# A change to a kernel

A Trainium2 kernel in Tile for eight cores. Each change is traced through the code before it is run; then its result is given, and at the end why.

## The inputs

From the reference program:

~~~python
D_MODEL = 1024
BATCH = 1
SEQ = 1024
DEPTH = 1
MEM_LEN = 256
RMS_EPS = 1e-6
SB_HEADS = 16
SB_HEAD_DIM = 64
SB_WIDTH = SB_HEADS * SB_HEAD_DIM
SB_BLOCK = 128
SSM_EXPAND = 2
SSM_INNER = SSM_EXPAND * D_MODEL
SSM_HEAD_DIM = 64
SSM_HEADS = SSM_INNER // SSM_HEAD_DIM
SSM_GROUPS = 4
SSM_STATE = 128
SSM_CONV = 4
SSM_CHUNK = 128
SSM_CONV_DIM = SSM_INNER + 2 * SSM_GROUPS * SSM_STATE
XA_HEADS = 4
XA_HEAD_DIM = D_MODEL // XA_HEADS
FFN_HIDDEN = ((8 * D_MODEL + 767) // 768) * 256
IN_SIZES = (SB_WIDTH, SB_WIDTH, SB_WIDTH, SSM_INNER, SSM_CONV_DIM, SSM_HEADS, D_MODEL, D_MODEL)
IN_WIDTH = 3 * SB_WIDTH + SSM_INNER + SSM_CONV_DIM + SSM_HEADS + 2 * D_MODEL
kernel_name = "hybrid_stickbreak_ssd_gated_block"
~~~

The reference program's inputs, by name, type and shape, before any split over the cores:

~~~text
x: bfloat16 [1, 1024, 1024]
mem: bfloat16 [1, 256, 1024]
g_pre_mix: bfloat16 [1, 1024]
w_in: bfloat16 [1, 1024, 10272]
conv_w: bfloat16 [1, 4, 3072]
conv_b: bfloat16 [1, 3072]
dt_bias: bfloat16 [1, 32]
a_log: bfloat16 [1, 32]
d_skip: bfloat16 [1, 32]
g_ssm_norm: bfloat16 [1, 2048]
w_br_att: bfloat16 [1, 1024, 1024]
w_br_ssm: bfloat16 [1, 2048, 1024]
w_mix_out: bfloat16 [1, 1024, 1024]
g_post_mix: bfloat16 [1, 1024]
g_pre_xa: bfloat16 [1, 1024]
g_mem: bfloat16 [1, 1024]
w_xq: bfloat16 [1, 1024, 1024]
w_xkv: bfloat16 [1, 1024, 2048]
w_xo: bfloat16 [1, 1024, 1024]
g_post_xa: bfloat16 [1, 1024]
g_pre_ffn: bfloat16 [1, 1024]
w_gu: bfloat16 [1, 1024, 5632]
w_down: bfloat16 [1, 2816, 1024]
g_post_ffn: bfloat16 [1, 1024]
~~~

## The kernel

This version passes the check below. Parts that the changes do not touch are left out, as marked.

~~~python
from concourse import mybir
import concourse.bass as bass
from concourse.libnrt import PhysicalAddress
from concourse.replica_groups import get_dma_mask_from_physical, logical_to_physical_core_id
from contextlib import ExitStack
BF = mybir.dt.bfloat16
HF = mybir.dt.float16
F32 = mybir.dt.float32
AF = mybir.ActivationFunctionType
ALU = mybir.AluOpType
AX = mybir.AxisListType
GROUPS = [list(range(8))]
EPS = 1e-6
def input_shard_spec():
    ax = ("core_a", "core_b", "hbm")
    return {"dt_bias": (None, ax), "a_log": (None, ax), "d_skip": (None, ax)}
def kernel(tc, ins, outs):
    nc = tc.nc
    with ExitStack() as es:
        _body(nc, tc, ins, outs, es)
def _body(nc, tc, ins, outs, es):
    A = lambda k: ins[k]
# ... lines 23 to 28 left out
    def big(dt=F32, name="big"):
        return ps.tile([128, 1024], dt, name=name, tag="big", bufs=2)
    def mm(dt=F32, name="mm"):
        return ps.tile([128, 512], dt, name=name, tag="mm", bufs=3)
    def wide(name, dt=HF):
        return ps.tile([128, 1024], dt, name=name, tag="mm", bufs=3)
    def wtile(shape, dt=BF, name="w"):
        return wp.tile(shape, dt, name=name, tag="w")
    def kxn(ap2d):
        return ap2d.rearrange("(k p) c -> p k c", p=128)
    def const(shape, dt, name):
        return cst.tile(shape, dt, name=name)
    def after(inst, prior):
        tc.add_manual_dep(inst.ins, prior.ins.name, mybir.DependencyInfo(mybir.DependencyClass.NoSync, mybir.DependencyReason.DATA), reason="order")
    def wait_for(inst, prior):
        tc.add_manual_dep(inst.ins, prior.ins.name, mybir.DependencyInfo(mybir.DependencyClass.Sync, mybir.DependencyReason.DATA), reason="order")
    dma = nc.sync.dma_start
# ... lines 46 to 48 left out
    dma(out=xh[0][:, 1, :], in_=xsrc[0, :, 1, :])
    dma(out=xh[0][:, 2:4, :], in_=xsrc[0, :, 2:4, :])
    rowa = const([128, 128], BF, "rowa")
    dve.memset(rowa[:], 0.0)
    dma(out=rowa[0:8, :], in_=A("g_pre_mix")[0].rearrange("(r c) -> r c", c=128))
    def row_load(name, src_row, n):
        t = const([128, n], BF, name)
        dma(out=t[:], in_=src_row.to_broadcast([128, n]))
        return t
    def wcols(t, lo, n, off):
        dma(out=t[:, :, lo:lo + n], in_=kxn(w_in[0, :, bass.ds(off, n)]))
    wqk = wtile([128, 8, 256], name="wqk")
# ... lines 61 to 63 left out
        dma(out=xh[1][:, q:q + 2, :], in_=xsrc[1, :, q:q + 2, :])
# ... lines 65 to 77 left out
    ident = const([128, 128], HF, "ident")
# ... lines 79 to 83 left out
    def keep_busy(n, lhsT, tag="acc"):
        for _ in range(n):
            p = ps.tile([128, 512], F32, name="idle", tag=tag, bufs=1 if tag == "acc" else 3)
            pe.matmul(out=p[:], lhsT=lhsT, rhs=ones[:].unsqueeze(1).to_broadcast([128, 4, 128]), start=True, stop=True)
# ... lines 88 to 92 left out
    triu = const([128, 128], HF, "triu")
# ... lines 94 to 109 left out
    orecv = const([128, 8, 128], HF, "orecv")
    def exchange(out_t, in_t, kind):
        with tc.collective(replica_groups=GROUPS, shared_outs=[out_t], sems=1) as cc:
            (recv,) = cc.sems
            kw = {"repeat": "R p f -> S p R f"} if kind == "ag" else {"rearrange": "R p S f -> S p R f"}
            inc = cc.remote_dma_broadcast_einops(out_t, in_t, remote_sem=recv, **kw)
            cc.wait_inc(recv, 16, acquire=[out_t])
    pows = []
    evacs = []
    def rms_pow(pool, mean, n, name, eng=pool_e, dt_=F32):
        r = pool.tile([128, n], F32, name=name, tag="rp" + str(n), bufs=4)
        pows.append(eng.tensor_scalar(out=r[:], in0=mean, scalar1=EPS, scalar2=None, op0=ALU.add))
        r2 = pool.tile([128, n], dt_, name=name + "p", tag="rq" + str(n) + str(dt_), bufs=4)
        pows.append(pool_e.tensor_tensor(out=r2[:], in0=r[:], in1=mhalf[:, 0:n], op=ALU.pow))
        return r2
# ... lines 125 to 127 left out
    kz = mp.tile([128, 2, 1024], HF, name="kz")
    dve.memset(kz[64:128, 0, :].bitcast(F32), 0.0)
    dve.memset(kz[0:64, 1, :].bitcast(F32), 0.0)
    vz = mp.tile([128, 8, 128], HF, name="vz")
    xraw = mb.tile([128, 4, 1027], HF, name="xraw", tag="xr")
# ... lines 133 to 135 left out
    def stats(src, nm):
        sq = mp.tile([128, 1024], BF, name=f"sq{nm}", tag="wt", bufs=7)
        ss = mb.tile([128, 1], F32, name=f"ss{nm}", tag="ss", bufs=4)
        act.activation(out=sq[:], in_=src, func=AF.Square, scale=1.0 / 32, accum_out=ss[:])
        return rms_pow(mb, ss[:], 1, f"r{nm}")
    def scale_t(src, r2, nm):
        dr = mb.tile([128, 128], HF, name=f"dr{nm}", tag="dr", bufs=2)
        evacs.append(dve.tensor_scalar(out=dr[:], in0=ident[:], scalar1=r2[:, 0:1], scalar2=None, op0=ALU.mult))
        t = big(F32, "tpx")
        for k in range(8):
            pe.matmul(out=t[:, k * 128:(k + 1) * 128], lhsT=src[:, k * 128:(k + 1) * 128], rhs=dr[:], start=True, stop=True)
        return t
    def evac_t(t, dst, gcols):
        g = gcols.unsqueeze(2).to_broadcast([128, 8, 128])
        evacs.append(dve.tensor_tensor(out=dst, in0=t[:].rearrange("p (k t) -> p k t", k=8), in1=g, op=ALU.mult))
    def norm_transpose(src, nm, dst, gcols):
        evac_t(scale_t(src, stats(src, nm), nm), dst, gcols)
    qT = mp.tile([128, 1024], HF, name="qT")
    zsi = mb.tile([128, 8, 256], HF, name="zsi")
    dtr = mb.tile([128, 8, 4], F32, name="dtr")
    def proj_half(w, lo, j, name):
        p = mm(F32, name)
        for k in range(8):
            pe.matmul(out=p[:], lhsT=w[:, k, lo:lo + 128], rhs=hT[j][:, k, :], start=(k == 0), stop=(k == 7))
        return p
    xsrc_ = lambda n: xh[n // 4][:, n % 4, :]
    xdst_ = lambda n: hT[n // 4][:, :, (n % 4) * 128:(n % 4 + 1) * 128]
    def xtile(n):
        norm_transpose(xsrc_(n), f"x{n}", xdst_(n), cola[:])
    def proj_vz(c):
        j, i = c // 4, c % 4
        p = mm(F32, "pvz")
        for k in range(8):
            pe.matmul(out=p[:, 0:388], lhsT=hT[j][:, k, i * 128:(i + 1) * 128], rhs=wvz[:, k, :], start=(k == 0), stop=(k == 7))
        act.activation(out=vz[:, c, :], in_=p[:, 0:128], func=AF.Copy)
        dve.tensor_tensor(out=dtr[:, c, :], in0=p[:, 384:388], in1=dtb[:], op=ALU.add)
        act.activation(out=zsi[:, c, :], in_=p[:, 128:384], func=AF.Copy)
# ... lines 173 to 183 left out
    dma(out=memt[:], in_=mem_d[0].rearrange("(a p) c -> p a c", p=128))
# ... lines 185 to 192 left out
    for nm, n in (("g_mem", 8), ("g_pre_xa", 8), ("g_pre_ffn", 8), ("g_ssm_norm", 16), ("g_post_mix", 8), ("g_post_xa", 8)):
        dma(out=rows[r:r + n, :], in_=A(nm)[0].rearrange("(r c) -> r c", c=128))
# ... lines 195 to 199 left out
        dma(out=rows[r:r + 4, :], in_=A("conv_w")[0, :, bass.ds(seg_off[s], 128)])
# ... lines 201 to 203 left out
        dma(out=rows[r:r + 1, :], in_=A("conv_b")[0:1, bass.ds(seg_off[s], 128)])
        r += 1
    wxkv = A("w_xkv")
    dma(out=wg[:, :, 256:384], in_=kxn(wxkv[0, :, bass.ds(pid * 128, 128)]))
    dma(out=wg[:, :, 384:512], in_=kxn(wxkv[0, :, bass.ds(pid * 128 + 1024, 128)]))
    xres = const([128, 1024], BF, "xres")
    dma(out=xres[:], in_=x_d[0, bass.ds(pid * 128, 128), :])
    gpf = row_load("gpf", A("g_post_ffn")[0:1, :], 1024)
    for j in range(2):
        sl = slice(j * 512, (j + 1) * 512)
        p = proj_half(wqk, 0, j, "pq")
        act.activation(out=qT[:, sl], in_=p[:], func=AF.Copy, scale=0.125)
        if j == 0:
            xtile(4)
        p = proj_half(wqk, 128, j, "pk")
        act.activation(out=kz[0:64, 0, sl], in_=p[0:64, :], func=AF.Copy)
        act.activation(out=kz[64:128, 1, sl], in_=p[64:128, :], func=AF.Copy)
        if j == 0:
            xtile(5)
        if j == 1:
            cols = const([128, 128], F32, "cols")
            tp = mm(BF, "tprow2")
            pe.transpose(out=tp[:, 0:128], in_=rows[:], identity=identb[:])
            dve.tensor_copy(out=cols[:], in_=tp[:, 0:128])
            gcols = lambda nm: cols[:, w_rows[nm]:w_rows[nm] + 8]
            gpp = const([128, 2, 8], F32, "gpp")
            gph = const([128, 8], F32, "gph")
            pool_e.tensor_scalar(out=gph[:], in0=gcols("g_post_mix"), scalar1=0.5, scalar2=None, op0=ALU.mult)
            for q_, (a_, b_) in enumerate((("g_post_mix", "g_pre_xa"), ("g_post_xa", "g_pre_ffn"))):
                pool_e.tensor_tensor(out=gpp[:, q_, :], in0=gcols(a_), in1=gcols(b_), op=ALU.mult)
# ... lines 234 to 239 left out
    na = mb.tile([128, 4], F32, name="na")
    act.activation(out=na[:], in_=alog[:], func=AF.Exp)
    def scores(ch, b, off, out_t, stop):
        for h in range(2):
            pe.matmul(out=out_t[:, h * 512 + off:(h + 1) * 512], lhsT=kz[:, h, b * 128:(b + 1) * 128], rhs=qT[:, ch * 512 + off:(ch + 1) * 512], start=True, stop=stop)
    def view(t, off):
        return t[:].rearrange("p (h t) -> p h t", h=2)[:, :, off:512]
    def diag_mask(ap):
        return pool_e.affine_select(out=ap, in_=ap, pattern=[[0, 2], [1, 128]], compare_op=ALU.is_gt, fill=0.0, base=0, channel_multiplier=-1)
    blocks = [(ch, b, max(0, b - 4 * ch) * 128) for ch in range(2) for b in range(4 * ch + 3, -1, -1)]
    gate = mb.tile([128, 8, 2, 128], HF, name="gate", tag="gate", bufs=1)
    bcT = mb.tile([128, 2, 1024], HF, name="bcT")
    xsT = mb.tile([128, 2, 1024], HF, name="xsT")
    L, convd, dvo, softs = {}, {}, {}, []
    def pass1(ch, b, off):
        t = big(F32, "z1")
        scores(ch, b, off, t, True)
        l = mp.tile([128, 2, 512 - off], BF, name=f"L{ch}_{b}")
        softs.append(act.activation(out=l[:], in_=view(t, off), func=AF.Softplus))
        if b >= 4 * ch:
            diag_mask(l[:, :, 0:128])
        L[ch, b] = l
    def conv_half(s, j, adder=pool_e):
        p = proj_half(wx, s * 128, j, "pxr")
        dst = xraw[:, s, 3 + j * 512:515 + j * 512]
        first = []
        if (s, j) == (0, 1):
            first.append(dve.tensor_copy(out=dst, in_=p[:]))
        else:
            act.activation(out=dst, in_=p[:], func=AF.Copy)
        if j == 0:
            return
        tap, ops = [], first
        for k in range(4):
            tk = mp.tile([128, 1024], HF, name=f"tap{k}", tag="wt", bufs=7)
            td = dve.tensor_scalar(out=tk[:], in0=xraw[:, s, k:k + 1024], scalar1=cols[:, r_cw + s * 4 + k:r_cw + s * 4 + k + 1], scalar2=None, op0=ALU.mult)
            tap.append(tk)
            ops.append(td)
        ad = adder.tensor_tensor(out=tap[0][:], in0=tap[0][:], in1=tap[1][:], op=ALU.add)
        if adder is dve:
            ops.append(ad)
        ops.append(dve.tensor_tensor(out=tap[2][:], in0=tap[2][:], in1=tap[3][:], op=ALU.add))
        cv = mp.tile([128, 1024], HF, name=f"cv{s}", tag="wt", bufs=7)
        ops.append(dve.tensor_tensor(out=cv[:], in0=tap[0][:], in1=tap[2][:], op=ALU.add))
        convd[s] = cv
        dvo[s] = ops
    def conv_act(s):
        dst = bcT[:, s - 2, :] if s >= 2 else xsT[:, s, :]
        return act.activation(out=dst, in_=convd[s][:], func=AF.Silu, bias=cols[:, r_cb + s:r_cb + s + 1])
    for i, (s, j) in enumerate([(2, 0), (2, 1), (3, 0), (3, 1), (0, 0), (0, 1)]):
        pass1(*blocks[2 * i])
        pass1(*blocks[2 * i + 1])
        conv_half(s, j, dve if s == 0 else pool_e)
    dt = mb.tile([128, 8, 4], F32, name="dt")
    last_sp = act.activation(out=dt[:], in_=dtr[:], func=AF.Softplus)
    for si in softs:
        after(last_sp, si)
    conv_half(1, 0)
    conv_half(1, 1, dve)
    silus = [conv_act(2), conv_act(3), conv_act(0)]
    for q in range(2):
        silus.append(act.activation(out=zsi[:, q * 4:(q + 1) * 4, :], in_=zsi[:, q * 4:(q + 1) * 4, :], func=AF.Silu))
    xT = const([128, 8, 128], HF, "xT")
    t = ps.tile([128, 1024], BF, name="tpx", tag="acc", bufs=1)
    for k in range(8):
        pe.transpose(out=t[:, k * 128:(k + 1) * 128], in_=xres[:, k * 128:(k + 1) * 128], identity=identb[:])
    xti = act.activation(out=xT[:], in_=t[:].rearrange("p (k t) -> p k t", k=8), func=AF.Copy)
    after(xti, silus[-1])
    silus.append(conv_act(1))
    after(silus[-1], xti)
    for si in silus:
        after(si, last_sp)
    def chain(seq):
        for a, b in zip(seq[:-1], seq[1:]):
            after(b, a)
    adt = mb.tile([128, 32], HF, name="adt")
    a3 = adt[:].rearrange("p (c h) -> p c h", c=8)
    dvq = [dve.scalar_tensor_tensor(out=a3, in0=dt[:], scalar=-1.0, in1=na[:].unsqueeze(1).to_broadcast([128, 8, 4]), op0=ALU.mult, op1=ALU.mult)]
    adtm = [mb.tile([128, 8, 128], HF, name=f"adtm{q}") for q in range(4)]
    def fill_adtm(eng, q):
        return eng.tensor_tensor(out=adtm[q][:], in0=stril[:].unsqueeze(1).to_broadcast([128, 8, 128]), in1=adt[:, q * 8:(q + 1) * 8].unsqueeze(2).to_broadcast([128, 8, 128]), op=ALU.mult)
    for q in range(4):
        fill_adtm(pool_e, q)
    dvq += dvo[0]
    pac = mm(F32, "pac")
    peq = [pe.matmul(out=pac[:, 0:32], lhsT=triu[:], rhs=adt[:], start=True, stop=True)]
    peq.append(pe.matmul(out=pac[:, 32:64], lhsT=ones[:], rhs=adt[:], start=True, stop=True))
    ex = mb.tile([128, 96], F32, name="ex")
    dvq.append(dve.tensor_copy(out=ex[:, 0:64], in_=pac[:, 0:64]))
    dvq.append(dve.tensor_tensor(out=ex[:, 64:96], in0=ex[:, 32:64], in1=ex[:, 0:32], op=ALU.subtract))
    cbm = mb.tile([128, 8, 128], HF, name="cbm")
    late = []
    for q in range(2):
        pc = mm(F32, "pc")
        for i in range(4):
            c = q * 4 + i
            peq.append(pe.matmul(out=pc[:, i * 128:(i + 1) * 128], lhsT=bcT[:, 0, c * 128:(c + 1) * 128], rhs=bcT[:, 1, c * 128:(c + 1) * 128], start=True, stop=True))
        (dvq if q == 0 else late).append(dve.tensor_tensor(out=cbm[:, q * 4:(q + 1) * 4, :], in0=pc[:].rearrange("p (c t) -> p c t", c=4), in1=triu[:].unsqueeze(1).to_broadcast([128, 4, 128]), op=ALU.mult))
    kvm = mb.tile([128, 512], HF, name="kvm")
    p = mm(F32, "pkv")
    for k in range(8):
        peq.append(pe.matmul(out=p[:, 0:256], lhsT=wg[:, k, 256:384], rhs=memT[:, k, :], start=(k == 0), stop=(k == 7)))
    late.append(dve.tensor_copy(out=kvm[:, 0:256], in_=p[:, 0:256]))
    p = mm(F32, "pvm")
    for i in range(2):
        for k in range(8):
            peq.append(pe.matmul(out=p[:, i * 128:(i + 1) * 128], lhsT=memT[:, k, i * 128:(i + 1) * 128], rhs=wg[:, k, 384:512], start=(k == 0), stop=(k == 7)))
    late.append(dve.tensor_copy(out=kvm[:, 256:512], in_=p[:, 0:256]))
    exchange(kvall[:], kvm[:], "ag")
    dvq += dvo[1]
    btok = mb.tile([128, 8, 128], HF, name="btok")
    t = wide("tb")
    for c in range(8):
        peq.append(pe.transpose(out=t[:, c * 128:(c + 1) * 128], in_=bcT[:, 0, c * 128:(c + 1) * 128], identity=ident[:]))
    late.append(dve.tensor_copy(out=btok[:], in_=t[:].rearrange("p (c f) -> p c f", c=8)))
    dcol = const([128, 2], F32, "dcol")
    for h in range(2):
        after(pool_e.tensor_copy(out=dcol[h * 64:(h + 1) * 64, :], in_=dskip[h * 64:(h + 1) * 64, h:4:2]), pows[-1])
    dgD = mb.tile([128, 2, 128], HF, name="dgD")
    for s in range(2):
        after(dve.tensor_scalar(out=dgD[:, s, :], in0=ident[:], scalar1=dcol[:, s:s + 1], scalar2=None, op0=ALU.mult), evacs[-1])
    dvq += late
    expi = act.activation(out=ex[:], in_=ex[:], func=AF.Exp)
    for si in silus:
        after(expi, si)
    eac = lambda c: ex[:, c * 4:c * 4 + 4]
    edc = lambda c: ex[:, 32 + c * 4:36 + c * 4]
    dte = ex[:, 64:96]
    b4 = lambda ap: ap.unsqueeze(2).to_broadcast([128, 4, 64])
    v4 = lambda ap: ap.rearrange("p (h f) -> p h f", h=4)
    xdw = mb.tile([128, 2, 8, 256], HF, name="xdw", tag="xr")
    for s in range(2):
        t = wide("txs")
        for c in range(8):
            peq.append(pe.transpose(out=t[:, c * 128:(c + 1) * 128], in_=xsT[:, s, c * 128:(c + 1) * 128], identity=ident[:]))
        dtq = dt[:, :, 2 * s:2 * s + 2].unsqueeze(3).to_broadcast([128, 8, 2, 64])
        dvq.append(dve.tensor_tensor(out=xdw[:, 0, :, s * 128:(s + 1) * 128].rearrange("p c (h f) -> p c h f", h=2), in0=t[:].rearrange("p (c h f) -> p c h f", c=8, h=2), in1=dtq, op=ALU.mult))
    chain(dvq)
    chain(peq[:-8])
    for c in range(7):
        pool_e.tensor_tensor(out=v4(xdw[:, 1, c, :]), in0=v4(xdw[:, 0, c, :]), in1=b4(dte[:, c * 4:c * 4 + 4]), op=ALU.mult)
    y = mb.tile([128, 8, 256], HF, name="y")
    prevs = [None]
    def decay(c):
        pd = mm(F32, "pd")
        for h in range(4):
            pe.matmul(out=pd[:, h * 128:(h + 1) * 128], lhsT=adtm[c // 2][:, c % 2 * 4 + h, :], rhs=triu[:], start=True, stop=True)
        dk = mb.tile([128, 4, 128], HF, name="dk", tag="dk", bufs=2)
        di = act.activation(out=dk[:], in_=pd[:].rearrange("p (h t) -> p h t", h=4), func=AF.Exp)
        after(di, expi)
        M = mb.tile([128, 4, 128], HF, name="M", tag="M", bufs=2)
        dve.tensor_tensor(out=M[:], in0=dk[:], in1=cbm[:, c, :].unsqueeze(1).to_broadcast([128, 4, 128]), op=ALU.mult)
        return M
    def chunk(c, M):
        po = mm(F32, "po")
        for s in range(2):
            pe.matmul(out=po[:, s * 128:(s + 1) * 128], lhsT=xsT[:, s, c * 128:(c + 1) * 128], rhs=dgD[:, s, :], start=True, stop=False)
            for h in (2 * s, 2 * s + 1):
                pe.matmul(out=po[:, h * 64:(h + 1) * 64], lhsT=M[:, h, :], rhs=xdw[:, 0, c, h * 64:(h + 1) * 64], start=False, stop=(h == 2 * s + 1))
        if c > 0:
            pe.matmul(out=po[:, 256:512], lhsT=bcT[:, 1, c * 128:(c + 1) * 128], rhs=prevs[0][:], start=True, stop=True)
            yo = mb.tile([128, 256], HF, name="yo", tag="yo", bufs=2)
            dve.tensor_tensor(out=v4(yo[:]), in0=v4(po[:, 256:512]), in1=b4(eac(c)), op=ALU.mult)
            yt = mb.tile([128, 256], HF, name="yt", tag="yt", bufs=2)
            dve.tensor_tensor(out=yt[:], in0=yo[:], in1=po[:, 0:256], op=ALU.add)
            dve.tensor_tensor(out=y[:, c, :], in0=yt[:], in1=zsi[:, c, :], op=ALU.mult)
        else:
            dve.tensor_tensor(out=y[:, c, :], in0=po[:, 0:256], in1=zsi[:, c, :], op=ALU.mult)
        if c < 7:
            pst = mm(F32, "pst")
            pe.matmul(out=pst[:, 0:256], lhsT=btok[:, c, :], rhs=xdw[:, 1, c, :], start=True, stop=True)
            nprev = mb.tile([128, 256], HF, name="prevh", tag="prevh", bufs=2)
            if c == 0:
                dve.tensor_copy(out=nprev[:], in_=pst[:, 0:256])
            else:
                dp = mb.tile([128, 256], HF, name="dp", tag="dp", bufs=2)
# ... lines 416 to 419 left out
    ynT = yn_s[:, 0:2048].rearrange("p (k t) -> p k t", k=16)
    oT = mp.tile([128, 8, 128], HF, name="oT")
    st = {}
    def flush(keep, top):
        acc = st["acc"]
        while len(st["pend"]) > keep:
            bb, oo, ww = st["pend"].pop(0)
            for tb in range(oo // 128, 4):
                for h in range(2):
                    st["done"] += 1
                    lo = tb * 128 + h * 64
                    mi = pe.matmul(out=acc[:, lo:lo + 64], lhsT=ww[:, h, tb * 128:(tb + 1) * 128], rhs=vz[:, bb, h * 64:(h + 1) * 64], start=(st["done"] == 1), stop=(st["done"] == 8 * top - 4))
                    if "tpy" in st:
                        after(mi, st["tpy"])
    def sums0():
        t = yn_s[:, 2048:3328].bitcast(BF).rearrange("p (h t) -> p h t", h=2)
        s1, s0 = t[:, :, 0:256], t[:, :, 256:640]
        l3, l2, l1 = (L[0, b][:] for b in (3, 2, 1))
        dve.tensor_copy(out=s1[:, :, 0:128], in_=l2[:, :, 0:128])
        dve.tensor_tensor(out=s1[:, :, 128:256], in0=l2[:, :, 128:256], in1=l3, op=ALU.add)
        dve.tensor_copy(out=s0[:, :, 0:128], in_=l1[:, :, 0:128])
        dve.tensor_tensor(out=s0[:, :, 128:384], in0=l1[:, :, 128:384], in1=s1, op=ALU.add)
        st["S0"] = {3: None, 2: l3, 1: s1, 0: s0}
    def block2(ch, b, off):
        top = 4 * ch + 3
        if b == top:
            st["S"] = mp.tile([128, 2, 512], BF, name="S", tag="S", bufs=1) if ch else None
            st["acc"] = ps.tile([128, 512], F32, name="oacc", tag="acc", bufs=1)
            st["done"], st["pend"] = 0, []
        S, acc = st["S"], st["acc"]
        soff = off + 128 if b >= 4 * ch else 0
        t = big(F32, "z2")
        l = L[ch, b]
        scores(ch, b, off, t, False)
        for h in range(2):
            lo = h * 512
            last = soff >= 512
            pe.matmul(out=t[:, lo + off:lo + 512], lhsT=ntril[:], rhs=l[:, h, :], start=False, stop=last)
            if not last:
                st["last"] = pe.matmul(out=t[:, lo + soff:lo + 512], lhsT=nones[:], rhs=S[:, h, soff:512] if ch else st["S0"][b][:, h, :], start=False, stop=True)
        w = mp.tile([128, 2, 512], HF, name="w", tag="wt", bufs=7)
        after(act.activation(out=w[:, :, off:512], in_=view(t, off), func=AF.Exp), expi)
        if b >= 4 * ch:
            st["mask"] = diag_mask(w[:, :, off:off + 128])
            if ch == 0 and b < 2:
                after(st["mask"], pows[-1])
        if b > 0 and ch:
            if b >= 4 * ch:
                dve.tensor_copy(out=S[:, :, off:off + 128], in_=l[:, :, 0:128])
                if off + 128 < 512:
                    dve.tensor_tensor(out=S[:, :, off + 128:512], in0=S[:, :, off + 128:512], in1=l[:, :, 128:], op=ALU.add)
            else:
                dve.tensor_tensor(out=S[:], in0=S[:], in1=l[:], op=ALU.add)
        st["pend"].append((b, off, w))
        if b == 0 and ch == 0:
            group_t()
        if b != top:
            flush(0 if b == 0 else 2, top)
        if b == 0:
            ot = mp.tile([128, 4, 128], HF, name="ot", tag="ot", bufs=1)
            act.copy(out=ot[:], in_=acc[:].rearrange("p (s t) -> p s t", s=4))
            t = mm(HF, "tpo")
            for tb in range(4):
                pe.transpose(out=t[:, tb * 128:(tb + 1) * 128], in_=ot[:, tb, :], identity=ident[:])
            dve.tensor_copy(out=oT[:, ch * 4:(ch + 1) * 4, :], in_=t[:].rearrange("p (s t) -> p s t", s=4))
    yg = yrecv[:].rearrange("p r f -> p (r f)")
    rgs = []
    def group_stats():
        for half in range(2):
            ssg = mb.tile([128, 2], F32, name=f"ssg{half}")
            for g in range(2):
                src = yg[:, (half * 2 + g) * 512:(half * 2 + g + 1) * 512]
                jk = mb.tile([128, 512], BF, name="jk", tag="M", bufs=2)
                dve.scalar_tensor_tensor(out=jk[:], in0=src, scalar=1.0 / 512, in1=src, op0=ALU.mult, op1=ALU.mult, accum_out=ssg[:, g:g + 1])
            rgs.append(rms_pow(mb, ssg[:], 2, f"rg{half}"))
            st["stats"] = pows[-2]
            st.setdefault("rg", pows[-2])
        for g in range(4):
            gs_ = yg[:, g * 512:(g + 1) * 512]
            dve.tensor_scalar(out=gs_, in0=gs_, scalar1=rgs[g // 2][:, g % 2:g % 2 + 1], scalar2=None, op0=ALU.mult)
    def group_t():
        for g in range(4):
            t = mm(HF, "tpy")
            for k in range(4):
                st["tpy"] = pe.transpose(out=t[:, k * 128:(k + 1) * 128], in_=yg[:, (g * 4 + k) * 128:(g * 4 + k + 1) * 128], identity=ident[:])
                after(st["tpy"], st["last"])
            c0 = w_rows["g_ssm_norm"] + g * 4
            if g == 3:
                for k in range(4):
                    act.activation(out=ynT[:, g * 4 + k, :], in_=t[:, k * 128:(k + 1) * 128], func=AF.Copy, scale=cols[:, c0 + k:c0 + k + 1])
            else:
                gb = cols[:, c0:c0 + 4].unsqueeze(2).to_broadcast([128, 4, 128])
                dve.tensor_tensor(out=ynT[:, g * 4:(g + 1) * 4, :], in0=t[:].rearrange("p (k t) -> p k t", k=4), in1=gb, op=ALU.mult)
    def gate_half(g, j):
        p = proj_half(wg, g * 128, j, "pg")
        ti = act.activation(out=gate[:, j * 4:(j + 1) * 4, g, :], in_=p[:].rearrange("p (s t) -> p s t", s=4), func=AF.Tanh, scale=0.5)
        after(ti, expi)
    gates = [(g, j) for j in range(2) for g in range(2)]
    order = [blk for blk in blocks if blk[0] == 1] + [blk for blk in blocks if blk[0] == 0]
    Ms = {0: decay(0)}
    nb = 0
    for step in "BCBGCBCGCBCBCBSBCCYBNBGBGXBB":
# ... lines 522 to 524 left out
        elif step == "C":
            c = len(Ms) - 1
            if c < 7:
                Ms[c + 1] = decay(c + 1)
            else:
                Ms[8] = None
            chunk(c, Ms[c])
        elif step == "G":
# ... lines 533 to 537 left out
        elif step == "N":
            group_stats()
        else:
            sums0()
    exchange(orecv[:], oT[:], "a2a")
    mx.close()
    tp_ = es.enter_context(tc.sbuf_pool(name="tok", bufs=1, reuse_waits="tile"))
    wq = es.enter_context(tc.sbuf_pool(name="wq", bufs=4, reuse_waits="tile"))
    loads = []
    def wload(name, src, k0, nk, c0, ncols, second=False):
        t = wq.tile([128, nk, ncols], BF, name=name, tag="wq") if second else wtile([128, nk, ncols], name=name)
        d = dma(out=t[:], in_=kxn(src[0, k0 * 128:(k0 + nk) * 128, c0:c0 + ncols]))
        if loads:
            after(d, loads[-1])
        loads.append(d)
        return t
    wss = [wload(f"wss{i}", A("w_br_ssm"), i * 4, 4, 0, 1024) for i in range(4)]
    wat = [wload(f"wat{i}", A("w_br_att"), i * 4, 4, 0, 1024) for i in range(2)]
    wmx = [wload(f"wmx{i}", A("w_mix_out"), i * 4, 4, 0, 1024) for i in range(2)]
    wxq = [wload(f"wxq{i}", A("w_xq"), i * 4, 4, 0, 1024, i == 1) for i in range(2)]
    wxo = [wload(f"wxo{i}", A("w_xo"), i * 4, 4, 0, 1024, True) for i in range(2)]
    pe_last, pe_hist, fmm = [None], [], []
    junk = tp_.tile([128, 512], BF, name="junk")
    def mm_cm(out_t, w_of, rhs_of, ks, m0, nm, nk, kout=False):
        loop = [(m, k) for k in ks for m in range(nm)] if kout else [(m, k) for m in range(nm) for k in ks]
        for m, k in loop:
            st_, sp_ = ((k, m) == (0, 0), (k, m) == (nk - 1, nm - 1)) if kout else (k == 0, k == nk - 1)
            pe_hist.append(pe.matmul(out=out_t[:, m * 128:(m + 1) * 128], lhsT=w_of(k, m0 + m), rhs=rhs_of(k), start=st_, stop=sp_))
        pe_last[0] = pe_hist[-1]
    def mm_part(t, h, ks, w_of, rhs_of):
        done = []
        for k in ks:
            for m in range(4):
                done.append(pe.matmul(out=t[:, m * 128:(m + 1) * 128], lhsT=w_of(k, h * 4 + m), rhs=rhs_of(k), start=(k == 0 and m == 0), stop=(k == 7 and m == 3)))
        return done
    def mm_split(w_of, rhs_of, ts):
        for k0 in (0, 4):
            for h in range(2):
                mm_part(ts[h], h, range(k0, k0 + 4), w_of, rhs_of)
        return ts
    bgp1 = tp_.tile([128, 8, 128], HF, name="bgp1")
    pool_e.tensor_tensor(out=bgp1[:], in0=xT[:], in1=gcols("g_pre_xa").unsqueeze(2).to_broadcast([128, 8, 128]), op=ALU.mult)
    wsel = lambda w: (lambda k, m: w[k // 4][:, k % 4, m * 128:(m + 1) * 128])
    gview = lambda g, h: gat[:, h * 4:(h + 1) * 4, g, :]
    v44 = lambda ap: ap.rearrange("p (m t) -> p m t", m=4)
    ms = [tp_.tile([128, 4, 128], F32, name=f"ms{h}") for h in range(2)]
    mgT = [tp_.tile([128, 4, 128], HF, name=f"mgT{h}") for h in range(2)]
    for h in range(2):
        t = mm(F32, "pbs")
        mm_cm(t, wsel(wss), lambda k: ynT[:, k, :], range(16), h * 4, 4, 16)
        if h == 0:
            wait_for(loads[7], st["tpy"])
            wait_for(loads[8], pe_hist[40])
        gate_op = dve.scalar_tensor_tensor(out=ms[h][:], in0=gview(1, h), scalar=1.0, in1=v44(t[:]), op0=ALU.add, op1=ALU.mult)
    for h in range(2):
        t = mm(F32, "pba")
        mm_cm(t, wsel(wat), lambda k: orecv[:, k, :], range(8), h * 4, 4, 8)
        ta = tp_.tile([128, 4, 128], F32, name="ta", tag="ta", bufs=2)
        dve.scalar_tensor_tensor(out=ta[:], in0=gview(0, h), scalar=1.0, in1=v44(t[:]), op0=ALU.add, op1=ALU.mult)
        dve.tensor_tensor(out=mgT[h][:], in0=ta[:], in1=ms[h][:], op=ALU.add)
    def token_factor(sq, name, dt_=F32, prior=None):
        p = mm(F32, name)
        for k in range(8):
            fi = pe.matmul(out=p[:, 0:1], lhsT=sq[k // 4][:, k % 4, :], rhs=cmean[:, 0:1], start=(k == 0), stop=(k == 7))
            if prior is not None:
                after(fi, prior)
            elif k == 0:
                fmm.append(fi)
        return rms_pow(tp_, p[:, 0:1], 1, name, dve, dt_)
    def row_of(rr, name, prior=None):
        p = big(F32, name)
        pi = pe.matmul(out=p[:, 0:128], lhsT=rr[:, 0:1].to_broadcast([128, 128]), rhs=ident[:], start=True, stop=True)
        if prior is not None:
            after(pi, prior)
        rb = tp_.tile([128, 128], HF, name=name + "b", tag="rb", bufs=2)
        ri = act.activation(out=rb[:], in_=p[:, 0:128], func=AF.Copy)
        return p[:, 0:128], rb, ri
    bc4 = lambda ap: ap.unsqueeze(2).to_broadcast([128, 4, 128])
    def post_norm(ts, base, bgp, g_post, gp_, name, half=1.0):
        halves = lambda dt_, nm: [tp_.tile([128, 4, 128], dt_, name=f"{name}{nm}{h}", tag=f"{nm}{h}", bufs=2 if nm == "n" else 1) for h in range(2)]
        u, v, sq, xn, hx, sq2 = halves(HF, "u"), halves(HF, "v"), halves(BF, "q"), halves(HF, "n"), halves(HF, "h"), halves(BF, "p")
        def gained(dst, h, g):
            return dve.scalar_tensor_tensor(out=dst[h][:], in0=v44(ts[h]), scalar=half, in1=bc4(g[:, h * 4:h * 4 + 4]), op0=ALU.mult, op1=ALU.mult)
        for h in range(2):
            act.activation(out=sq[h][:], in_=v44(ts[h]), func=AF.Square, scale=half)
        gh = gph if half != 1.0 else gcols(g_post)
        ops = [gained(v, 0, gp_), gained(u, 0, gcols(g_post))]
        tf = token_factor(sq, name + "f", HF)
        ops.append(pows[-2])
        ops.append(gained(v, 1, gp_))
        def u_piece(k):
            ai = act.activation(out=u[1][:, k, :], in_=v44(ts[1])[:, k, :], func=AF.Copy, scale=gh[:, 4 + k:5 + k])
            after(ai, aseq[-1]) if aseq else None
            aseq.append(ai)
            if k == 0:
                wait_for(ai, ops[-1])
# ... lines 634 to 662 left out
    xqT = [tp_.tile([128, 4, 128], HF, name=f"xqT{h}") for h in range(2)]
    pT = [tp_.tile([128, 2, 128], HF, name=f"pT{h}") for h in range(4)]
    xoT = [tp_.tile([128, 4, 128], HF, name=f"xoT{h}") for h in range(2)]
    scs, pexs, dens = [], [], []
    def head_scores(h):
        sc = mm(F32, "psc") if h % 2 else big(F32, "psc")
        for j in range(2):
            pe.matmul(out=sc[:, 0:256], lhsT=xqT[h // 2][:, (2 * h + j) % 4, :], rhs=kvall[:, 2 * h + j, 0:256], start=(j == 0), stop=(j == 1))
        scs.append(sc)
    def soft_a(h):
        mxc = tp_.tile([128, 1], F32, name=f"mxc{h}")
        nmx = tp_.tile([128, 1], F32, name=f"nmx{h}")
        den = tp_.tile([128, 1], F32, name=f"den{h}")
        pex = tp_.tile([128, 256], HF, name=f"pex{h}")
        dve.tensor_reduce(out=mxc[:], in_=scs[h][:, 0:256], axis=AX.X, op=ALU.max)
        dve.tensor_scalar(out=nmx[:], in0=mxc[:], scalar1=r2n[:, 0:1], scalar2=None, op0=ALU.mult)
        xi = act.activation(out=pex[:], in_=scs[h][:, 0:256], func=AF.Exp, scale=r2s[:, 0:1], bias=nmx[:], accum_out=den[:])
        if len(softs_x) == 1:
            after(xi, parts_x[0])
        softs_x.append(xi)
        pexs.append(pex)
        dens.append(den)
    def soft_b(h):
        rdn = tp_.tile([128, 1], F32, name=f"rdn{h}")
        dve.reciprocal(out=rdn[:], in_=dens[h][:])
        dve.tensor_scalar(out=pexs[h][:], in0=pexs[h][:], scalar1=rdn[:, 0:1], scalar2=None, op0=ALU.mult)
        t = mm(HF, "tpp")
        for j in range(2):
            pe.transpose(out=t[:, j * 128:(j + 1) * 128], in_=pexs[h][:, j * 128:(j + 1) * 128], identity=ident[:])
        (act.copy if h == 2 else dve.tensor_copy)(out=pT[h][:], in_=t[:, 0:256].rearrange("p (j t) -> p j t", j=2))
    def values(hb):
        t = mm(F32, "pxo")
        for m in range(4):
            R = hb * 4 + m
            for j in range(2):
                pe.matmul(out=t[:, m * 128:(m + 1) * 128], lhsT=kvall[:, R, 256 + j * 128:384 + j * 128], rhs=pT[R // 2][:, j, :], start=(j == 0), stop=(j == 1))
        act.activation(out=xoT[hb][:], in_=v44(t[:]), func=AF.Copy)
    tq = [big(F32, "pxq0")[:, 0:512], ps.tile([128, 512], F32, name="pxq1", tag="acc", bufs=1)[:]]
    parts, softs_x = [], []
    plan = (((0, range(0, 4)), (1, range(0, 2)), (0, range(4, 8))), ((1, range(2, 8)),))
    def query(hb):
        for h, ks in plan[hb]:
            part = mm_part(tq[h], h, ks, wsel(wxq), lambda k: h2[k // 4][:, k % 4, :])
            if parts:
                after(part[0], parts[-1])
            parts.append(part[-1])
        return act.activation(out=xqT[hb][:], in_=v44(tq[hb]), func=AF.Copy)
    query(0)
    r2 = token_factor(sq2, "f2", prior=parts[-1])
    r2s = tp_.tile([128, 1], F32, name="r2s")
    r2n = tp_.tile([128, 1], F32, name="r2n")
    pool_e.tensor_scalar(out=r2n[:], in0=r2[:, 0:1], scalar1=-1.0 / 16, scalar2=None, op0=ALU.mult)
    f2_done = pool_e.tensor_scalar(out=r2s[:], in0=r2[:, 0:1], scalar1=1.0 / 16, scalar2=None, op0=ALU.mult)
    bgp2 = tp_.tile([128, 8, 128], HF, name="bgp2")
    for h in range(2):
        bi = pool_e.tensor_tensor(out=bgp2[:, h * 4:h * 4 + 4, :], in0=x1[h], in1=bc4(gcols("g_pre_ffn")[:, h * 4:h * 4 + 4]), op=ALU.mult)
    after(bi, f2_done)
    head_scores(0)
    head_scores(1)
    soft_a(0)
    parts_x = [query(1)]
    after(parts_x[0], softs_x[0])
    soft_a(1)
    head_scores(2)
    head_scores(3)
    for h in range(2):
        soft_b(h)
    values(0)
    for h in (2, 3):
        soft_a(h)
# ... lines 733 to 735 left out
    to = [ps.tile([128, 512], F32, name="pxo20", tag="acc", bufs=1)[:], big(F32, "pxo21")[:, 0:512]]
    ts = mm_split(wsel(wxo), lambda k: xoT[k // 4][:, k % 4, :], to)
    x2, h3, sq3 = post_norm(ts, x1, bgp2, "g_post_xa", gpp[:, 1, :], "x2")
    actT = tp_.tile([128, 22, 128], HF, name="actT")
    rb3 = None
    for i in range(6):
        nb = 4 if i < 5 else 2
        wgate = wload(f"wgt{i}", A("w_gu"), 0, 8, i * 512, nb * 128, i == 0)
        wup = wload(f"wup{i}", A("w_gu"), 0, 8, 2816 + i * 512, nb * 128)
        tg = mm(F32, "pg2")
        mm_cm(tg, lambda k, m: wgate[:, k, m * 128:(m + 1) * 128], lambda k: h3[k // 4][:, k % 4, :], range(8), 0, nb, 8, i == 0)
        if rb3 is None:
            r3 = token_factor(sq3, "f3", HF, pe_last[0])
        tu = mm(F32, "pu2")
        mm_cm(tu, lambda k, m: wup[:, k, m * 128:(m + 1) * 128], lambda k: h3[k // 4][:, k % 4, :], range(8), 0, nb, 8)
        if rb3 is None:
            rb3 = row_of(r3, "r3", pe_last[0])[1]
        rbb = rb3[:].unsqueeze(1).to_broadcast([128, nb, 128])
        vn = lambda ap: ap.rearrange("p (m t) -> p m t", m=nb)
        gs = tp_.tile([128, nb, 128], F32, name="gs", tag="gs", bufs=2)
        dve.tensor_tensor(out=gs[:], in0=vn(tg[:, 0:nb * 128]), in1=rbb, op=ALU.mult)
        sg = tp_.tile([128, nb, 128], HF, name="sg", tag="sg", bufs=2)
        act.activation(out=sg[:], in_=gs[:], func=AF.Silu)
        us = tp_.tile([128, nb, 128], HF, name="us", tag="us", bufs=2)
        dve.tensor_tensor(out=us[:], in0=vn(tu[:, 0:nb * 128]), in1=rbb, op=ALU.mult)
        dve.tensor_tensor(out=actT[:, i * 4:i * 4 + nb, :], in0=us[:], in1=sg[:], op=ALU.mult)
    last_gu = pe_last[0]
    fin = [wtile([128, 8, 512], name=f"fin{j}") for j in range(2)]
    for f in fin:
        pool_e.memset(f[:], 0.0)
    x2t = tp_.tile([128, 1024], HF, name="x2t")
    t = big(HF, "tx2")
    for k in range(8):
        after(pe.transpose(out=t[:, k * 128:(k + 1) * 128], in_=x2[k // 4][:, k % 4, :], identity=ident[:]), last_gu)
    act.activation(out=x2t[:], in_=t[:], func=AF.Copy)
    wdn = [wload(f"wdn{i}", A("w_down"), i * 4, 4 if i < 5 else 2, 0, 1024, i < 4) for i in range(6)]
    tgd = tp_.tile([128, 1024], F32, name="tgd")
    ssd = [tp_.tile([128, 1], F32, name=f"ssd{i}") for i in range(5)]
    for j, (a, b) in enumerate(((0, 512), (512, 768), (768, 1024))):
# ... lines 775 to 780 left out
        if j == 2:
            pool_e.tensor_tensor(out=ssd[4][:], in0=ssd[2][:], in1=ssd[3][:], op=ALU.add)
            rr = tp_.tile([128, 1], F32, name="rfin")
            pool_e.tensor_tensor(out=rr[:], in0=ssd[4][:], in1=mhalf[:, 0:1], op=ALU.pow)
        dve.tensor_tensor(out=tgd[:, a:b], in0=t, in1=gpf[:, a:b], op=ALU.mult)
    o = tp_.tile([128, 1024], BF, name="xout")
# ... lines 787 to 801 left out
        dma(out=outs[0][0, :, j * 512:(j + 1) * 512].rearrange("(r p) f -> p r f", p=128), in_=fin[j][:])
~~~

## The check

Each version is built for the chip and then run in the instruction-level simulator with its race detector on. The run must end, and the outputs must be finite and agree with the reference within bounds. A version can fail by a data race, a semaphore race, a deadlock, NaN or inf, wrong values, a read of memory that it has not written, or a refusal by the build. The simulator fills memory that was never written with NaN and refuses most reads of bytes that still belong to an earlier tile. Tile gives a tile its slot at its first write; tiles of one tag take their slots in the order in which the code first writes them, while other ready work may be reordered; a deadlock over slots is found when the kernel is built.

## Change 1, to the kernel above

~~~diff
--- before.py
+++ after.py
@@ -250,7 +250,7 @@
     gate = mb.tile([128, 8, 2, 128], HF, name="gate", tag="gate", bufs=1)
     bcT = mb.tile([128, 2, 1024], HF, name="bcT")
     xsT = mb.tile([128, 2, 1024], HF, name="xsT")
-    L, convd, dvo, softs = {}, {}, {}, []
+    L, convd, dvo, softs, xe = {}, {}, {}, [], {}
     def pass1(ch, b, off):
         t = big(F32, "z1")
         scores(ch, b, off, t, True)
@@ -266,7 +266,7 @@
         if (s, j) == (0, 1):
             first.append(dve.tensor_copy(out=dst, in_=p[:]))
         else:
-            act.activation(out=dst, in_=p[:], func=AF.Copy)
+            xe[s, j] = act.activation(out=dst, in_=p[:], func=AF.Copy)
         if j == 0:
             return
         tap, ops = [], first
@@ -296,17 +296,15 @@
         after(last_sp, si)
     conv_half(1, 0)
     conv_half(1, 1, dve)
-    silus = [conv_act(2), conv_act(3), conv_act(0)]
-    for q in range(2):
-        silus.append(act.activation(out=zsi[:, q * 4:(q + 1) * 4, :], in_=zsi[:, q * 4:(q + 1) * 4, :], func=AF.Silu))
+    zs = [act.activation(out=zsi[:, q * 4:(q + 1) * 4, :], in_=zsi[:, q * 4:(q + 1) * 4, :], func=AF.Silu) for q in range(2)]
+    aq = [conv_act(2), zs[0], xe[1, 0], conv_act(3), xe[1, 1], conv_act(0), zs[1]]
     xT = const([128, 8, 128], HF, "xT")
     t = ps.tile([128, 1024], BF, name="tpx", tag="acc", bufs=1)
     for k in range(8):
         pe.transpose(out=t[:, k * 128:(k + 1) * 128], in_=xres[:, k * 128:(k + 1) * 128], identity=identb[:])
     xti = act.activation(out=xT[:], in_=t[:].rearrange("p (k t) -> p k t", k=8), func=AF.Copy)
-    after(xti, silus[-1])
-    silus.append(conv_act(1))
-    after(silus[-1], xti)
+    aq.append(xti)
+    silus = [aq[0], aq[1], aq[3], aq[5], aq[6]]
     for si in silus:
         after(si, last_sp)
     def chain(seq):
@@ -334,31 +332,33 @@
         for i in range(4):
             c = q * 4 + i
             peq.append(pe.matmul(out=pc[:, i * 128:(i + 1) * 128], lhsT=bcT[:, 0, c * 128:(c + 1) * 128], rhs=bcT[:, 1, c * 128:(c + 1) * 128], start=True, stop=True))
-        (dvq if q == 0 else late).append(dve.tensor_tensor(out=cbm[:, q * 4:(q + 1) * 4, :], in0=pc[:].rearrange("p (c t) -> p c t", c=4), in1=triu[:].unsqueeze(1).to_broadcast([128, 4, 128]), op=ALU.mult))
+        late.append(dve.tensor_tensor(out=cbm[:, q * 4:(q + 1) * 4, :], in0=pc[:].rearrange("p (c t) -> p c t", c=4), in1=triu[:].unsqueeze(1).to_broadcast([128, 4, 128]), op=ALU.mult))
     kvm = mb.tile([128, 512], HF, name="kvm")
     p = mm(F32, "pkv")
     for k in range(8):
         peq.append(pe.matmul(out=p[:, 0:256], lhsT=wg[:, k, 256:384], rhs=memT[:, k, :], start=(k == 0), stop=(k == 7)))
-    late.append(dve.tensor_copy(out=kvm[:, 0:256], in_=p[:, 0:256]))
+    aq.append(act.activation(out=kvm[:, 0:256], in_=p[:, 0:256], func=AF.Copy))
     p = mm(F32, "pvm")
     for i in range(2):
         for k in range(8):
             peq.append(pe.matmul(out=p[:, i * 128:(i + 1) * 128], lhsT=memT[:, k, i * 128:(i + 1) * 128], rhs=wg[:, k, 384:512], start=(k == 0), stop=(k == 7)))
-    late.append(dve.tensor_copy(out=kvm[:, 256:512], in_=p[:, 0:256]))
+    aq.append(act.activation(out=kvm[:, 256:512], in_=p[:, 0:256], func=AF.Copy))
     exchange(kvall[:], kvm[:], "ag")
     dvq += dvo[1]
+    silus.append(conv_act(1))
+    aq.append(silus[-1])
+    chain(aq)
     btok = mb.tile([128, 8, 128], HF, name="btok")
     t = wide("tb")
     for c in range(8):
         peq.append(pe.transpose(out=t[:, c * 128:(c + 1) * 128], in_=bcT[:, 0, c * 128:(c + 1) * 128], identity=ident[:]))
-    late.append(dve.tensor_copy(out=btok[:], in_=t[:].rearrange("p (c f) -> p c f", c=8)))
+    btok_op = (dve.tensor_copy(out=btok[:], in_=t[:].rearrange("p (c f) -> p c f", c=8)))
     dcol = const([128, 2], F32, "dcol")
     for h in range(2):
         after(pool_e.tensor_copy(out=dcol[h * 64:(h + 1) * 64, :], in_=dskip[h * 64:(h + 1) * 64, h:4:2]), pows[-1])
     dgD = mb.tile([128, 2, 128], HF, name="dgD")
     for s in range(2):
         after(dve.tensor_scalar(out=dgD[:, s, :], in0=ident[:], scalar1=dcol[:, s:s + 1], scalar2=None, op0=ALU.mult), evacs[-1])
-    dvq += late
     expi = act.activation(out=ex[:], in_=ex[:], func=AF.Exp)
     for si in silus:
         after(expi, si)
@@ -367,6 +367,7 @@
     dte = ex[:, 64:96]
     b4 = lambda ap: ap.unsqueeze(2).to_broadcast([128, 4, 64])
     v4 = lambda ap: ap.rearrange("p (h f) -> p h f", h=4)
+    dvq += late
     xdw = mb.tile([128, 2, 8, 256], HF, name="xdw", tag="xr")
     for s in range(2):
         t = wide("txs")
@@ -374,6 +375,7 @@
             peq.append(pe.transpose(out=t[:, c * 128:(c + 1) * 128], in_=xsT[:, s, c * 128:(c + 1) * 128], identity=ident[:]))
         dtq = dt[:, :, 2 * s:2 * s + 2].unsqueeze(3).to_broadcast([128, 8, 2, 64])
         dvq.append(dve.tensor_tensor(out=xdw[:, 0, :, s * 128:(s + 1) * 128].rearrange("p c (h f) -> p c h f", h=2), in0=t[:].rearrange("p (c h f) -> p c h f", c=8, h=2), in1=dtq, op=ALU.mult))
+    dvq.append(btok_op)
     chain(dvq)
     chain(peq[:-8])
     for c in range(7):
@@ -480,7 +482,9 @@
             act.copy(out=ot[:], in_=acc[:].rearrange("p (s t) -> p s t", s=4))
             t = mm(HF, "tpo")
             for tb in range(4):
-                pe.transpose(out=t[:, tb * 128:(tb + 1) * 128], in_=ot[:, tb, :], identity=ident[:])
+                ti = pe.transpose(out=t[:, tb * 128:(tb + 1) * 128], in_=ot[:, tb, :], identity=ident[:])
+                if tb == 0:
+                    st["tpo"] = ti
             dve.tensor_copy(out=oT[:, ch * 4:(ch + 1) * 4, :], in_=t[:].rearrange("p (s t) -> p s t", s=4))
     yg = yrecv[:].rearrange("p r f -> p (r f)")
     rgs = []
@@ -586,6 +590,7 @@
         t = mm(F32, "pbs")
         mm_cm(t, wsel(wss), lambda k: ynT[:, k, :], range(16), h * 4, 4, 16)
         if h == 0:
+            after(st["tpo"], pe_hist[20])
             wait_for(loads[7], st["tpy"])
             wait_for(loads[8], pe_hist[40])
         gate_op = dve.scalar_tensor_tensor(out=ms[h][:], in0=gview(1, h), scalar=1.0, in1=v44(t[:]), op0=ALU.add, op1=ALU.mult)
@@ -717,12 +722,14 @@
     for h in range(2):
         bi = pool_e.tensor_tensor(out=bgp2[:, h * 4:h * 4 + 4, :], in0=x1[h], in1=bc4(gcols("g_pre_ffn")[:, h * 4:h * 4 + 4]), op=ALU.mult)
     after(bi, f2_done)
+    late_gain = bi
     head_scores(0)
     head_scores(1)
     soft_a(0)
     parts_x = [query(1)]
     after(parts_x[0], softs_x[0])
     soft_a(1)
+    wait_for(late_gain, softs_x[1])
     head_scores(2)
     head_scores(3)
     for h in range(2):
~~~

### Trace

**1. The hunks, in order.**
- `xe = {}` and `xe[s, j] = act.activation(...)` record ScalarE evacuations of `pxr` into `xraw`. No new instruction.
- The `zsi` Silus are created first. `aq` orders conv_act(2), zs[0], xe[1,0], conv_act(3), xe[1,1], conv_act(0), zs[1], then `xti`. `silus` is rebuilt by index.
- The q=0 `cbm` product moves from `dvq` to `late`. The two `kvm` copies move from VectorE to ScalarE and join `aq`.
- `conv_act(1)` moves after the exchange and ends `aq`. `chain(aq)` follows.
- The `btok` copy becomes `btok_op`, last in `dvq`. `dvq += late` moves down a few lines.
- `st["tpo"]` records the first transpose of tile `tpo` (PSUM tag "mm", 3 slots).
- `after(st["tpo"], pe_hist[20])` is added beside the `pbs` matmuls (tag "mm").
- `late_gain` (GpSimd, `bgp2`) gets a Sync wait on `softs_x[1]`.

**2. Names and indices.** Does `xe[1, 1]` exist? `conv_half` takes the VectorE branch only for `(0, 1)`, so (1,0) and (1,1) both store an entry. `aq` after `xti` is 0 conv2, 1 zs0, 2 xe10, 3 conv3, 4 xe11, 5 conv0, 6 zs1, 7 xti. `[aq[0], aq[1], aq[3], aq[5], aq[6]]` is then exactly the five Silus. Each is placed after `last_sp`, and `silus.append(conv_act(1))` inherits that order through the chain. Every member of `aq` is on ScalarE.

**3. ScalarE chain against conv data.** Can `aq` wait on something behind itself? conv_act(2) and conv_act(3) read `convd[2]` and `convd[3]`, which `dvo[2]` and `dvo[3]` finish; neither needs xe10 or xe11. conv_act(0) needs `dvo[0]`, whose input half (0,0) is evacuated earlier by ScalarE and half (0,1) by VectorE. `dvo[0]` follows the `adt` product, which needs `dt` from `last_sp`, before every Silu. The tag "wt" has 7 slots. While s=1 runs, its taps wait for xe11, behind conv_act(2) and conv_act(3), so cv0 and four taps make 5 live at worst, and `cv1` finds a free slot. Assigned in rotation instead, tap1 of s=1 would wait for cv3, hence conv_act(3), which precedes xe11; no member of `dvo[1]` precedes conv_act(3). No cycle appears.

**4. The "mm" slots around the middle.** Tiles in write order: pxr10, pxr11, pac, pc0, pc1, pkv, pvm, tb, txs0, txs1, pd. With slots A, B, C in rotation:
- pac C; pc0 A after xe10; pc1 B after xe11; pkv C after the `ex` copy.
- pvm A after cbm0. cbm0 now sits behind `dvo[1]`, whose taps need xe10 and xe11, aq[2] and aq[4]. Those precede `kvm` and do not need pvm.
- tb B after cbm1; txs0 C after the first kvm copy, aq[8].
- txs1 A after the second kvm copy, aq[9]. Its transposes read `xsT[:, 1]`, from conv_act(1), aq[10].
- pd B after `btok_op`, behind both `xdw` products; these need txs0 and txs1, already placed.

Every wait points backward. `peq[:-8]` drops exactly the eight txs1 transposes.

**5. `kvm` and the exchange.** Who writes `kvm` before the send? Columns 0:256 and 256:512 are written by the two activations, both before `exchange(kvall[:], kvm[:], "ag")` in the code, so the data dependence is tracked. ScalarE may read fp32 PSUM and write fp16 SBUF. conv_act(1) comes later in `aq` and the exchange does not need it. The `recv` semaphore has the same wait as before.

**6. `xdw` over `xraw`.** Both use tag "xr". The last readers of `xraw` are taps in `dvo[1]`, in `dvq` ahead of the `xdw` products. Closed by `dvq += dvo[1]`.

**7. `late_gain`.** `softs_x[1]` exists after `soft_a(1)`. It needs `r2s` and `r2n`; `after(bi, f2_done)` puts `bi` behind both producers on the GpSimd queue. Nothing printed between `bi` and that Exp reads `bgp2`; its use is in `post_norm` for x2 later (partly left out). The edge points to an instruction created later but closes no loop.

**8. `tpo` against `pbs`: which instructions are named?** The string "BCBGCBCGCBCBCBSBCCYBNBGBGXBB" holds 12 B steps, matching 8 blocks of ch=1 then 4 of ch=0. The B branch itself is left out, but `order` ends at (0, 0). So `st["tpo"]` is last set in the b == 0 part of ch = 0: the tb = 0 transpose, which is the first write of that `tpo` tile, from `t = mm(HF, "tpo")`.

`pe_hist` is first filled by `mm_cm(t, wsel(wss), ..., range(16), h * 4, 4, 16)` with `kout=False`: m outer, k inner. Entries 0..15 are m=0, entry 16 is m=1 k=0, and entry 20 is m=1 k=4. It writes columns 128:256 of the first `pbs`, from `t = mm(F32, "pbs")`. That tile's first write is `pe_hist[0]`.

**9. Does the new edge agree with slot order?** Both tiles carry `tag="mm", bufs=3`. In code order the final `tpo` transpose is written first; after it come `exchange(orecv...)`, pool changes, loads and `bgp1`, then `pbs`. Tiles of one tag are first written in code order, so `pbs` gets its slot and its first matmul only after `tpo` has had its own first write:
- `pe_hist[0]` comes after `st["tpo"]` (tag order).
- `pe_hist[20]` needs the slot of `pbs`, taken at `pe_hist[0]`.
- `st["tpo"]` comes after `pe_hist[20]` (the new edge).

Could free slots help? With three slots one may be free, but the order of first writes is still tpo, then pbs; a spare slot does not let `pbs` overtake. Could a different transpose be meant? The record is made under `if tb == 0`, exactly the first write. Had it been tb = 1, the slot would already be taken and no loop would arise. A NoSync edge is still an ordering edge for the scheduler, so its kind does not soften the loop.

**10. Comparison with older edges.** `wait_for(loads[7], st["tpy"])` and `wait_for(loads[8], pe_hist[40])` hold back weight loads of `wmx1` and `wxq0`, which the `pbs` product does not read. `wss` is loads[0..3], so those edges are loop-free. The new edge differs: it holds back a first write in the same tag as its own predecessor.

**11. Weighing.** The middle reordering, the `kvm` move and the `late_gain` wait close without fault. The `tpo` edge yields a cycle tpo → pbs first write → pe_hist[20] → tpo, independent of timing and present on every schedule. It would be met while the kernel is scheduled at build, before any value is computed. The forecast is a deadlock over the "mm" slots.

Verdict before the run: it deadlocks (chance of passing: 10 in 100).

### Result

The version deadlocked.

~~~text
concourse.bass_interp.DeadlockException: Deadlock detected!
Core 0, ins I-1414, InstMatmult from kernel.py::485 deadlocked waiting for instruction I-1483, InstMatmult from kernel.py::569 to start in instruction I-1414
Core 0, ins I-1415, InstMatmult from kernel.py::485 deadlocked waiting for instruction I-1414, InstMatmult from kernel.py::485 to start in instruction I-1415
Core 0, ins I-1416, InstMatmult from kernel.py::485 deadlocked waiting for instruction I-1414, InstMatmult from kernel.py::485 to start in instruction I-1416
Core 0, ins I-1418, InstTensorCopy from kernel.py::488 deadlocked waiting for instruction I-1415, InstMatmult from kernel.py::485 to complete in instruction I-1418
Core 0, ins I-1418, InstTensorCopy from kernel.py::488 deadlocked waiting for instruction I-1417, InstMatmult from kernel.py::485 to complete in instruction I-1418
Core 0, ins I-1418, InstTensorCopy from kernel.py::488 deadlocked waiting for instruction I-1414, InstMatmult from /
~~~

## Trying a fix

Step 9 found this loop. I-1414, line 485, is the tb = 0 `tpo` transpose; I-1483, line 569, is `pe_hist[20]`, whose `pbs` follows `tpo` in tag "mm". The last `tpo` needs another tag: "acc", whose `oacc` it already waits for through `ot`. The message is cut.

~~~diff
--- before.py
+++ after.py
@@ -481,5 +481,5 @@
             ot = mp.tile([128, 4, 128], HF, name="ot", tag="ot", bufs=1)
             act.copy(out=ot[:], in_=acc[:].rearrange("p (s t) -> p s t", s=4))
-            t = mm(HF, "tpo")
+            t = mm(HF, "tpo") if ch else ps.tile([128, 512], HF, name="tpo", tag="acc", bufs=1)
             for tb in range(4):
                 ti = pe.transpose(out=t[:, tb * 128:(tb + 1) * 128], in_=ot[:, tb, :], identity=ident[:])
~~~

With the last `tpo` in "acc", `pbs` no longer follows it in "mm", so `pe_hist[20]` can start first. Its inputs `ynT` and `wss` do not need `oT`. The 1 KiB tile fits the one "acc" slot, and the next printed "acc" tile, `pxq1`, comes later. The risk is a left-out `keep_busy` between them, or a scheduler that rejects a forward edge within TensorE. Both seem less likely than a pass. Chance of passing: 77 in 100.

The patched version passed the check.

The pass confirms that the loop ran through the shared tag "mm": the edge and every other line of the change stay. The patch cures the fault. It gives up some freedom in "acc": with `bufs=1`, later tiles there wait until the last `tpo` has been copied into `oT`. The left-out `keep_busy` was only named as a risk. No hunk was tested alone, and the patched version was not run on a chip.

## Why change 1 failed

The check's rule decides it: tiles of one tag are first written in code order, even with a slot free. A NoSync edge must agree with that order just as a Sync edge must. Before the change the last `tpo` also came ahead of `pbs` in "mm", but nothing made the earlier tile wait for a matmul into the later one.

On a chip. The build stops while the instructions are being ordered, so no program exists and nothing reaches a chip.

The trace in hindsight. The forecast was right, and by the real cause. Step 9 decided it, using step 8's identification of both instructions; 12 B steps, entry 20 as m=1, k=4, and the `tb == 0` first write all recount correctly.

Step 7 is false where it says the edge puts `bi` "behind both producers on the GpSimd queue". `after(bi, f2_done)` names one instruction, the `r2s` product, and says nothing of `r2n`. What puts `bi` after `r2n` is the added wait on `softs_x[1]`, whose bias `nmx` is computed from `r2n`. The step's finding survives, because neither `r2n` nor that Exp needs `bi`.

The patched version keeps the ScalarE chain, the `kvm` move and the `late_gain` wait, and the findings of steps 3 to 7 that these close agree with its pass. The B branch that calls `block2` and part of `post_norm` were left out; step 8's reading of the former fits the message.

To carry over. When a change adds an ordering edge from a later instruction back onto an earlier one, check whether the held instruction is, or must come before, the first write of a tile, and whether the later instruction writes, or depends on a write to, a later tile of the same tag. If both hold, first-write order and the edge form a cycle, even with NoSync and even with slots free.
